# A change to a kernel

A Trainium2 kernel in raw Bass for eight cores. Each change is traced through the code before it is run; then its result is given, and at the end why.

## The reference

~~~python
import jax, jax.numpy as jnp
from jax import lax
import numpy as np
D_MODEL = 1024
BATCH = 2
SEQ = 8192
DEPTH = 2
N_META = 16
CONV_WIDTH = 3
N_HEADS = 16
HEAD_DIM = 64
N_KV_HEADS = 4
Q_PER_KV = N_HEADS // N_KV_HEADS
WINDOW = 128
BLOCK = 128
ROPE_THETA = 10000.0
N_GROUPS = 4
EXPERTS_PER_GROUP = 8
N_EXPERTS = N_GROUPS * EXPERTS_PER_GROUP
TOP_K = 2
D_EXPERT = 256
N_A_LAYERS = DEPTH // 2
N_B_LAYERS = DEPTH - N_A_LAYERS
NORM_EPS = 1e-5
NEG_INF = -1e30
kernel_name = "yoco_shortconv_swa_sink_hier_moe"
def rms_norm(x, g):
    xf = x.astype(jnp.float32)
    y = xf * lax.rsqrt(jnp.mean(xf * xf, axis=-1, keepdims=True) + NORM_EPS)
    return (y * g.astype(jnp.float32)).astype(x.dtype)
def rope(x, pos):
    half = HEAD_DIM // 2
    inv_freq = ROPE_THETA ** (-jnp.arange(half, dtype=jnp.float32) / half)
    ang = pos.astype(jnp.float32)[:, None] * inv_freq[None, :]
    cos = jnp.cos(ang)[None, :, None, :]
    sin = jnp.sin(ang)[None, :, None, :]
    xf = x.astype(jnp.float32)
    x1, x2 = xf[..., :half], xf[..., half:]
    out = jnp.concatenate([x1 * cos - x2 * sin, x2 * cos + x1 * sin], axis=-1)
    return out.astype(x.dtype)
def short_conv_mixer(xn, w_in, conv_w, w_out):
    gate_b, gate_c, v = jnp.split(xn @ w_in, 3, axis=-1)
    u = gate_c * v
    L = u.shape[1]
    up = jnp.pad(u, ((0, 0), (CONV_WIDTH - 1, 0), (0, 0)))
    conv = up[:, 0:L] * conv_w[0]
    for i in range(1, CONV_WIDTH):
        conv = conv + up[:, i:i + L] * conv_w[i]
    return (gate_b * conv) @ w_out
def _to_blocks(t, pad):
    widths = [(0, 0), (pad, 0)] + [(0, 0)] * (t.ndim - 2)
    t = jnp.pad(t, widths)
    return t.reshape((t.shape[0], t.shape[1] // BLOCK, BLOCK) + t.shape[2:])
def _band(tb):
    widths = [(0, 0), (1, 0)] + [(0, 0)] * (tb.ndim - 2)
    prev = jnp.pad(tb[:, :-1], widths)
    return jnp.concatenate([prev, tb], axis=2)
def shared_kv(h, kv_norm_g, w_kv, pos):
    B, L, _ = h.shape
    pad = (-L) % BLOCK
    k, v = jnp.split(rms_norm(h, kv_norm_g) @ w_kv, 2, axis=-1)
    k = rope(k.reshape(B, L, N_KV_HEADS, HEAD_DIM), pos)
    v = v.reshape(B, L, N_KV_HEADS, HEAD_DIM)
    return _band(_to_blocks(k, pad)), _band(_to_blocks(v, pad))
def sliding_window_attention(xn, w_q, w_o, sinks, k_band, v_band, pos):
    B, L, _ = xn.shape
    pad = (-L) % BLOCK
    n_blk = (L + pad) // BLOCK
    q = rope((xn @ w_q).reshape(B, L, N_HEADS, HEAD_DIM), pos)
    q = _to_blocks(q, pad).reshape(B, n_blk, BLOCK, N_KV_HEADS, Q_PER_KV, HEAD_DIM)
    s = jnp.einsum('bnqkgd,bnjkd->bnkgqj', q, k_band,
                   preferred_element_type=jnp.float32) * (HEAD_DIM ** -0.5)
    qi = jnp.arange(BLOCK)[:, None]
    kj = jnp.arange(2 * BLOCK)[None, :]
    diff = qi - kj + BLOCK
    band = (diff >= 0) & (diff < WINDOW)
    kpos = (jnp.arange(n_blk)[:, None] - 1) * BLOCK + kj - pad
    valid = band[None] & (kpos >= 0)[:, None, :]
    s = jnp.where(valid[None, :, None, None], s, NEG_INF)
    sink = jnp.broadcast_to(
        sinks.astype(jnp.float32).reshape(1, 1, N_KV_HEADS, Q_PER_KV, 1, 1),
        s.shape[:-1] + (1,))
    p = jax.nn.softmax(jnp.concatenate([s, sink], axis=-1), axis=-1)[..., :-1]
    o = jnp.einsum('bnkgqj,bnjkd->bnqkgd', p.astype(v_band.dtype), v_band)
    o = o.reshape(B, n_blk * BLOCK, N_HEADS * HEAD_DIM)[:, pad:]
    return o @ w_o
def hierarchical_moe(xn, rg_w, rg_b, re_w, re_b, w_gate, w_up, w_down):
    shape = xn.shape
    t = xn.reshape(-1, shape[-1])
    T = t.shape[0]
    g_logits = (t @ rg_w + rg_b).astype(jnp.float32)
    g_idx = jnp.argmax(g_logits, axis=-1)
    g_w = jnp.take_along_axis(jax.nn.softmax(g_logits, axis=-1), g_idx[:, None], axis=-1)
    e_logits = (t @ re_w + re_b).astype(jnp.float32).reshape(T, N_GROUPS, EXPERTS_PER_GROUP)
    e_sel = jnp.take_along_axis(e_logits, g_idx[:, None, None], axis=1)[:, 0]
    top_v, top_i = lax.top_k(e_sel, TOP_K)
    top_w = jax.nn.softmax(top_v, axis=-1) * g_w
    expert_id = g_idx[:, None] * EXPERTS_PER_GROUP + top_i
    combine = jnp.sum(jax.nn.one_hot(expert_id, N_EXPERTS, dtype=jnp.float32)
                      * top_w[..., None], axis=1).astype(t.dtype)
    out = jnp.zeros_like(t)
    for e in range(N_EXPERTS):
        hdn = jax.nn.silu(t @ w_gate[e]) * (t @ w_up[e])
        out = out + (hdn * combine[:, e:e + 1]) @ w_down[e]
    return out.reshape(shape)
def setup_inputs(seed: int = 0) -> dict:
    key = jax.random.key(seed)
    ks = jax.random.split(key, 21)
    D, F, E, G = D_MODEL, D_EXPERT, N_EXPERTS, N_GROUPS
    nrm = lambda k, s, sc: jax.random.normal(k, s, jnp.float32) * sc
    gain = lambda k, s: 1.0 + 0.02 * jax.random.normal(k, s, jnp.float32)
    return {
        "x": nrm(ks[0], (BATCH, SEQ, D), 1.0),
        "meta_tokens": nrm(ks[1], (N_META, D), 1.0),
        "conv_norm_g": gain(ks[2], (N_A_LAYERS, D)),
        "conv_w_in": nrm(ks[3], (N_A_LAYERS, D, 3 * D), D ** -0.5),
        "conv_w": nrm(ks[4], (N_A_LAYERS, CONV_WIDTH, D), CONV_WIDTH ** -0.5),
        "conv_w_out": nrm(ks[5], (N_A_LAYERS, D, D), D ** -0.5),
        "kv_norm_g": gain(ks[6], (D,)),
        "w_kv": nrm(ks[7], (D, 2 * N_KV_HEADS * HEAD_DIM), D ** -0.5),
        "attn_norm_g": gain(ks[8], (N_B_LAYERS, D)),
        "w_q": nrm(ks[9], (N_B_LAYERS, D, N_HEADS * HEAD_DIM), D ** -0.5),
        "w_o": nrm(ks[10], (N_B_LAYERS, N_HEADS * HEAD_DIM, D), (N_HEADS * HEAD_DIM) ** -0.5),
        "sinks": nrm(ks[11], (N_B_LAYERS, N_HEADS), 0.5),
        "ffn_norm_g": gain(ks[12], (DEPTH, D)),
        "router_group_w": nrm(ks[13], (DEPTH, D, G), D ** -0.5),
        "router_group_b": nrm(ks[14], (DEPTH, G), 0.01),
        "router_expert_w": nrm(ks[15], (DEPTH, D, E), D ** -0.5),
        "router_expert_b": nrm(ks[16], (DEPTH, E), 0.01),
        "w_gate": nrm(ks[17], (DEPTH, E, D, F), D ** -0.5),
        "w_up": nrm(ks[18], (DEPTH, E, D, F), D ** -0.5),
        "w_down": nrm(ks[19], (DEPTH, E, F, D), F ** -0.5),
        "final_norm_g": gain(ks[20], (D,)),
    }
def reference(x, meta_tokens, conv_norm_g, conv_w_in, conv_w, conv_w_out, kv_norm_g, w_kv,
              attn_norm_g, w_q, w_o, sinks, ffn_norm_g, router_group_w, router_group_b,
              router_expert_w, router_expert_b, w_gate, w_up, w_down, final_norm_g):
    B = x.shape[0]
    meta = jnp.broadcast_to(meta_tokens.astype(x.dtype)[None], (B, N_META, x.shape[-1]))
    h = jnp.concatenate([meta, x], axis=1)
    pos = jnp.arange(h.shape[1], dtype=jnp.int32)
    k_band, v_band = None, None
    for layer in range(DEPTH):
        if layer < N_A_LAYERS:
            i = layer
            h = h + short_conv_mixer(rms_norm(h, conv_norm_g[i]), conv_w_in[i], conv_w[i], conv_w_out[i])
        else:
            j = layer - N_A_LAYERS
            if j == 0:
                k_band, v_band = shared_kv(h, kv_norm_g, w_kv, pos)
            h = h + sliding_window_attention(rms_norm(h, attn_norm_g[j]), w_q[j], w_o[j], sinks[j],
                                             k_band, v_band, pos)
        h = h + hierarchical_moe(rms_norm(h, ffn_norm_g[layer]), router_group_w[layer],
                                 router_group_b[layer], router_expert_w[layer], router_expert_b[layer],
                                 w_gate[layer], w_up[layer], w_down[layer])
    h = rms_norm(h, final_norm_g)
    return h[:, N_META:]
~~~

## The kernel

This version passes the check below. Parts that the changes do not touch are left out, as marked.

~~~python
import numpy as np
from contextlib import ExitStack
import concourse.bass as bass
import concourse.mybir as mybir
from concourse.bass_utils import run_bass_kernel_spmd
F32 = mybir.dt.float32
BF16 = mybir.dt.bfloat16
ALU = mybir.AluOpType
AF = mybir.ActivationFunctionType
AX = mybir.AxisListType
I32 = mybir.dt.int32
U16 = mybir.dt.uint16
D = 1024
NCH = 8
# ... lines 15 to 18 left out
TT = HALO + OWN
NKV = TT - 2
NKB = NKV // 128
NE = 32
EPS = 1e-5
TW = 256
CAP = 160
OVROWS = 2048
NSLOT = 32 * CAP + 16 * OVROWS
def n_overflow(T):
    top = -(-(T - CAP) // 128)
    best = 0
    for k in range(1, 33):
        if k * (CAP + 1) > 2 * T:
            break
        best = max(best, min(k + (2 * T - k * (CAP + 1)) // 128, k * top))
    return best
CST = {}
NCST = 0
for _k, _n in (("base", 32), ("rest", 32), ("delta", 32), ("turn", 32), ("w4", 4), ("w32", 32), ("thr", 16), ("j", 40), ("i32", 32), ("one32", 32),
               ("p", 1)):
    CST[_k] = (NCST, _n)
    NCST += _n
NOV = [n_overflow(TT - 2), n_overflow(OWN)]
ALONE = 2
CONV_TILES = [(0, 130)] + [(HALO + TW * k, TW) for k in range(OWN // TW)]
TILES = [[(2, 128)] + [(HALO + TW * k, TW) for k in range(OWN // TW)], [(HALO + TW * k, TW) for k in range(OWN // TW)]]
NT0 = len(CONV_TILES)
class Eng:
    def __init__(self, eng, start):
        self.eng = eng
        self.start = start
        self.seen = {}
    def wait_ge(self, sem, n):
        n += self.start.get(sem.name, 0) if n > 0 else 0
        if n > self.seen.get(sem.name, 0):
# ... lines 55 to 61 stand in the diff
        return nc.dram_tensor(name, list(shape), dt, kind="ExternalInput").ap()
    xT_d = din("xT", [D, TT])
    gains_d = din("gains", [128, 6, 8])
    ident_d = din("ident", [128, 128])
    w_in_d = din("w_in", [8, 128, 3 * D])
    cw_d = din("cw", [128, 8, 3])
    w_out_d = din("w_out", [D, D])
    wk_d = din("wk", [128, 2048])
    wv_d = din("wv", [128, 2048])
    wq_d = din("wq", [128, 8192])
    wo_d = din("wo", [128, 8192])
    sinkrow_d = din("sinkrow", [2, 1024])
    esc_d = din("esc", [128, 2])
    mask_d = din("mask", [128, 256])
    cos_d = din("cos", [128, NKV])
    sin_d = din("sin", [128, NKV])
    kbias_d = din("kbias", [128, 3 * NKB])
    wr_d = din("wr", [2, D, 36])
    rb_d = din("rb", [2, 128, 36])
    wcat_d = [din("wcat%d" % l, [NE * 128, 6144]) for l in range(2)]
    cst_d = din("cst", [128, NCST])
    triu_d = din("triu", [128, 128])
    outT = nc.dram_tensor("outT", [D, OWN], F32, kind="ExternalOutput").ap()
    xs = nc.dram_tensor("xs", [NSLOT, D], U16).ap()
    ys = nc.dram_tensor("ys", [NSLOT, D], I32).ap()
    wb_d = [nc.dram_tensor("wb%d" % l, [NE * 128, 6144], BF16).ap() for l in range(2)]
    with ExitStack() as es:
        made, spare, start = {}, [], {}
        def S(name):
            if name not in made:
                fresh = name.rstrip("0123456789") in SOFT or not spare
                made[name] = es.enter_context(nc.semaphore(name)) if fresh else spare.pop()
            return made[name]
        def retire(names, n):
            for name in names:
                sem = made.pop(name)
# ... lines 98 to 112 left out
        def sb(stack, name, shape, dt):
            nsb[0] += 1
            return stack.enter_context(nc.sbuf_tensor("sb%d_%s" % (nsb[0], name), list(shape), dt))
# ... lines 116 to 120 left out
        ps = es.enter_context(nc.psum_tensor("psb", [128, 4096], F32))
# ... lines 122 to 131 left out
        arena = sb(es, "arena", [128, 4, 6144], BF16)
        flat = arena[:, :, :].rearrange("p a b -> p (a b)")
# ... lines 134 to 152 left out
        SEQS = []
        for l in range(2):
            seq, done = [], 0
            for e in range(NE):
                seq.append(("m", e))
                late, of = e - ALONE + 2, NE - ALONE
                want = (late * NOV[l] + of - 1) // of if late > 0 else 0
                while done < min(want, NOV[l]):
                    seq.append(("o", done))
                    done += 1
            SEQS.append(seq)
# ... lines 164 to 183 left out
        def gm(l, e):
            return e + NE * l
        def go(l, j):
            return j + NOV[0] * l
        nbar = [0]
        def barrier(waits, table=None):
# ... lines 190 to 195 left out
            if table is not None:
                overflow_dve(table)
# ... lines 198 to 202 left out
        def SS_pe(sq, bank, n, lo, hi):
            for c in range(lo, hi):
                mm = nc.tensor.matmul(ph(bank, 0, n), lhsT=onesb[:], rhs=sq[:, c, :n], start=(c == 0), stop=(c == NCH - 1))
            return mm
# ... lines 207 to 266 left out
        def dispatch_pe(l, d, i, B):
# ... lines 268 to 277 left out
            elif i == g["route"]:
# ... lines 279 to 281 left out
                for b in range(nb):
                    for c in range(NCH):
                        pe.wait_ge(S("x32"), 8 * D_ + c + 1)
                        mm = nc.tensor.matmul(ps[:, 3584 + 64 * b:3584 + 64 * b + 36], lhsT=B["x32"][:, c, 128 * b:128 * b + 128], rhs=B["wr"][:, c, :],
                                              start=(c == 0), stop=(c == NCH - 1))
                mm.then_inc(S("logits"), 1)
# ... lines 288 to 293 left out
            elif i == g["place"]:
# ... lines 295 to 301 left out
                for b in range(nb):
                    mm = nc.tensor.matmul(ps[:, base + 64:base + 96], lhsT=ones1[:], rhs=B["selb"][:, b, :], start=(b == 0), stop=(b == nb - 1))
                mm.then_inc(S("place"), 1)
        def rows_pe(l, d, b, B):
            pe.wait_ge(S("xnb"), 2 * tile_id(l, d) + 2)
            pv = ps[:, 3584:4096].bitcast(BF16)
            for c in range(NCH):
                mm = nc.tensor.transpose(out=pv[:, c * 128:(c + 1) * 128], in_=B["xnb"][:, c, 128 * b:128 * b + 128], identity=identb[:])
            mm.then_inc(S("rowsT"), 1)
# ... lines 311 to 413 left out
        def overflow_dve(l):
            J = NOV[l]
            room = arena[:, 3, :].bitcast(F32)
            le, lc = room[:, 800:800 + 32 * J], room[:, 800 + 32 * J:800 + 64 * J]
            O, at = {}, 512
            for k, n in (("nov", 32), ("cum", 32), ("ej", J), ("cp", J), ("bj", J), ("cn", J), ("ri", J), ("iv", J)):
                O[k] = room[:, at:at + n]
                at += n
            O["g"] = room[:, 0:512].rearrange("p (e x) -> p e x", e=32)
            le = le.rearrange("p (j x) -> p j x", j=J)
            lc = lc.rearrange("p (j x) -> p j x", j=J)
            jr = c_j[:, 0:J]
            def V(ins):
                nrv[0] += 1
                ins.then_inc(S("rv"), 1)
                dve.wait_ge(S("rv"), nrv[0])
            jx = lambda ap: ap.unsqueeze(2).to_broadcast([128, J, 32])
            xj = lambda ap: ap.unsqueeze(1).to_broadcast([128, J, 32])
            V(nc.vector.tensor_tensor(out=O["g"], in0=cnt[l][:].unsqueeze(2).to_broadcast([128, 32, 16]),
                                      in1=c_thr.unsqueeze(1).to_broadcast([128, 32, 16]), op=ALU.is_gt))
            V(nc.vector.tensor_reduce(out=O["nov"], in_=O["g"], axis=AX.X, op=ALU.add))
            V(nc.vector.tensor_tensor_scan(out=O["cum"], data0=c_one32, data1=O["nov"], initial=0.0, op0=ALU.mult, op1=ALU.add))
            V(nc.vector.tensor_tensor(out=le, in0=xj(O["cum"]), in1=jx(jr), op=ALU.is_le))
            V(nc.vector.tensor_reduce(out=O["ej"], in_=le, axis=AX.X, op=ALU.add))
            V(nc.vector.tensor_tensor(out=lc, in0=le, in1=xj(O["cum"]), op=ALU.mult))
            V(nc.vector.tensor_reduce(out=O["cp"], in_=lc, axis=AX.X, op=ALU.max))
            V(nc.vector.tensor_tensor(out=O["bj"], in0=jr, in1=O["cp"], op=ALU.subtract))
            V(nc.vector.tensor_tensor(out=le, in0=xj(c_i32), in1=jx(O["ej"]), op=ALU.is_equal))
            V(nc.vector.tensor_tensor(out=lc, in0=le, in1=xj(cnt[l][:]), op=ALU.mult))
            V(nc.vector.tensor_reduce(out=O["cn"], in_=lc, axis=AX.X, op=ALU.add))
            V(nc.vector.tensor_scalar(out=O["ri"], in0=O["bj"], scalar1=128.0, scalar2=c_p, op0=ALU.mult, op1=ALU.add))
            V(nc.vector.scalar_tensor_tensor(out=O["iv"], in0=O["cn"], scalar=-float(CAP), in1=O["ri"], op0=ALU.add, op1=ALU.is_le))
            V(nc.vector.tensor_scalar(out=O["iv"], in0=O["iv"], scalar1=float(1 << 20), scalar2=float(32 * CAP), op0=ALU.mult, op1=ALU.add))
            V(nc.vector.scalar_tensor_tensor(out=O["iv"], in0=O["ej"], scalar=float(OVROWS), in1=O["iv"], op0=ALU.mult, op1=ALU.add))
            V(nc.vector.tensor_tensor(out=O["iv"], in0=O["iv"], in1=O["ri"], op=ALU.add))
            V(nc.vector.tensor_scalar(out=O["ri"], in0=O["ri"], scalar1=-2.0, scalar2=float(-15 * OVROWS - 1), op0=ALU.mult, op1=ALU.add))
            V(nc.vector.scalar_tensor_tensor(out=O["ri"], in0=O["ej"], scalar=16.0, in1=O["ri"], op0=ALU.is_ge, op1=ALU.mult))
            V(nc.vector.tensor_tensor(out=O["iv"], in0=O["iv"], in1=O["ri"], op=ALU.add))
# ... lines 452 to 459 stand in the diff
            nc.gpsimd.dma_start(out=wb_d[l][e * 128:(e + 1) * 128, :], in_=wcat_d[l][e * 128:(e + 1) * 128, :]).then_inc(S("cp%d%d" % (l, i % 4)), 16)
        def load_w(l, e):
            g = gm(l, e)
            nc.gpsimd.dma_start(out=arena[:, g % 3, :], in_=wcat_d[l][e * 128:(e + 1) * 128, :]).then_inc(S("w%d" % (g % 3)), 16)
        def load_copied(l, e):
            g, i = gm(l, e), COPIED[l].index(e)
            sp.wait_ge(S("cp%d%d" % (l, i % 4)), 16 * (i // 4 + 1))
            nc.sync.dma_start(out=arena[:, g % 3, :], in_=wb_d[l][e * 128:(e + 1) * 128, :]).then_inc(S("wc%d" % (g % 3)), 16)
        def weights_at(l, e):
            g = gm(l, e)
            mine = [x for x in range(g + 1) if x % 3 == g % 3 and (x % NE in COPIED[x // NE]) == (e in COPIED[l])]
            return "wc%d" % (g % 3) if e in COPIED[l] else "w%d" % (g % 3), 16 * len(mine)
        nc.gpsimd.dma_start(out=h[:, :, x_cols(0)], in_=xT3[:, :, x_cols(0)]).then_inc(S("x0"), 16)
        nc.gpsimd.dma_start(out=triu[:], in_=triu_d[:]).then_inc(S("triu"), 16)
        nc.sync.dma_start(out=gains[:], in_=gains_d[:]).then_inc(S("consts"), 16)
        nc.sync.dma_start(out=ident[:], in_=ident_d[:]).then_inc(S("consts"), 16)
        nc.sync.dma_start(out=cst[:], in_=cst_d[:]).then_inc(S("consts"), 16)
        dve.wait_ge(S("consts"), 48)
        nc.vector.tensor_copy(out=identb[:], in_=ident[:])
        nc.vector.memset(ones1[:], 1.0)
        nc.vector.memset(onesb[:], 1.0 / D)
        nc.vector.memset(epsb[:], EPS)
        nc.vector.memset(cnt[0][:], 0.0)
        nc.vector.memset(cnt[1][:], 0.0).then_inc(S("made"), 1)
        pe.wait_ge(S("triu"), 16)
        for e in (pe, act, dve):
            e.wait_ge(S("made"), 1)
            e.wait_ge(S("consts"), 48)
        def phase_conv():
            with ExitStack() as st:
                w_out = sb(st, "w_out", [128, NCH, D], BF16)
                cw = sb(st, "cw", [128, 8, 3], F32)
                zrow = sb(st, "zrow", [128, D], BF16)
                rstd = sb(st, "rstdA", [128, TW], F32)
                xn = [sb(st, "xnA%d" % i, [128, NCH, TW], BF16) for i in range(2)]
                gcs = [sb(st, "gcs%d" % i, [128, TW], F32) for i in range(2)]
# ... lines 496 to 502 left out
                def wcol(j, c, part):
                    a = (j % 2) * 3072 + (c * 3 + part) * 128
                    return arena[:, j // 2, a:a + 128]
# ... lines 506 to 509 left out
                def conv_pool():
                    for j in range(8):
                        if j == 1:
                            nc.gpsimd.dma_start(out=h[:, :, x_cols(1)], in_=xT3[:, :, x_cols(1)]).then_inc(S("x1"), 16)
                        nc.gpsimd.dma_start(out=arena[:, j // 2, (j % 2) * 3072:(j % 2) * 3072 + 3072], in_=w_in_d[j]).then_inc(S("win%d" % j), 16)
# ... lines 515 to 522 left out
                    for k in range(STEPS):
                        for d in range(NT0):
                            dispatch_pool(0, d, k - 8 * (d + 1) - 7, B)
                        if k >= 12 and k % 4 == 0 and (k - 12) // 4 < len(COPIED[0]):
                            pool.wait_ge(S("jval"), min(k, NS))
                            copy_w(0, (k - 12) // 4)
                        if k == NS - 1:
                            for e in range(3):
                                pool.wait_ge(S("jval"), NS - 8 + 2 * e + 2)
                                load_w(0, e)
                def J_pe(s):
# ... lines 534 to 539 left out
                    for part, (bank, half) in enumerate(((bA, 0), (bA, 1), (bB, 0))):
                        if part == 2:
                            pe.wait_ge(S("u"), s - 1)
                        for c in range(NCH):
                            mm = nc.tensor.matmul(ph(bank, half, n), lhsT=wcol(j, c, part), rhs=xn[ti % 2][:, c, :n],
                                                  start=(c == 0), stop=(c == NCH - 1))
                        if part:
                            mm.then_inc(S(("jgate", "jval")[part - 1]), 1)
                def WOUT_pe(d, o):
# ... lines 549 to 552 left out
                    for jo in (2 * o, 2 * o + 1):
                        for c in range(NCH):
                            mm = nc.tensor.matmul(ph(4 + o % 2, jo % 2, n), lhsT=w_out[:, c, jo * 128:(jo + 1) * 128], rhs=y[d % 2][:, c, :n],
                                                  start=(c == 0), stop=(c == NCH - 1))
                    mm.then_inc(S("wo"), 1)
                def SSA_pe(ti, half):
# ... lines 559 to 561 left out
                    mm = SS_pe(xn[ti % 2], 6, CONV_TILES[ti][1], 4 * half, 4 * half + 4)
                    if half:
                        mm.then_inc(S("ssA"), 1)
# ... lines 565 to 698 left out
        def phase_moe(l):
            with ExitStack() as st:
                T2 = CAP - 128
                J = NOV[l]
                seq = SEQS[l]
                K = len(seq)
                G0 = len(SEQS[0]) * l
                wov = sb(st, "wov", [128, 6144], BF16)
                xo = [sb(st, "xo%d" % i, [128, D], BF16) for i in range(5)]
# ... lines 708 to 716 left out
                def w_of(kind, i):
                    if kind == "m":
                        return arena[:, gm(l, i) % 3, :]
                    return arena[:, 3, :] if go(l, i) % 2 == 0 else wov[:, :]
                def wait_weights(kind, i):
# ... lines 722 to 724 left out
                    else:
                        pe.wait_ge(S("wo%d" % (go(l, i) % 2)), 16 * (go(l, i) // 2 + 1))
# ... lines 727 to 729 left out
                        gh = e // 4 + 8 * l
                        sp.wait_ge(S("turn"), turn_id[("h", l, e // 4 - 2)] + 1 if e >= 8 else 0)
                        nc.sync.dma_start(out=xh[gh % 2][:].bitcast(U16), in_=xs[4096 + e * T2:4096 + e * T2 + 128, :]).then_inc(S("xh%d" % (gh % 2)), 16)
                    sp.wait_ge(S("turn"), turn_id[("m", l, e - 3)] + 1 if e >= 3 else 0)
                    nc.sync.dma_start(out=xg[g % 3][:].bitcast(U16), in_=xs[e * 128:(e + 1) * 128, :]).then_inc(S("xg%d" % (g % 3)), 16)
                def moe_sp():
                    for q in range(2):
                        sp.wait_ge(S("sc%d" % q), sc_count(q, NKB + 16 * l))
                    for e in range(3):
                        load_x(e)
                    for k in range(K):
                        for kk in (0, 1, 2, 3) if k == 0 else (k + 3,):
                            if kk < K and seq[kk][0] == "m" and seq[kk][1] + 3 < NE:
                                load_x(seq[kk][1] + 3)
                        kind, i = seq[k]
                        if kind == "m":
                            g = gm(l, i)
                            sp.wait_ge(S("ymc"), g + 1)
                            nc.sync.dma_start(out=ys[i * 128:(i + 1) * 128, :], in_=ym[g % 2][:].bitcast(I32)).then_inc(S("ym%d" % (g % 2)), 16)
                            if i + 3 < NE and i + 3 in COPIED[l]:
                                sp.wait_ge(S("down"), G0 + k + 1)
                                load_copied(l, i + 3)
                            sp.wait_ge(S("y67"), G0 + k + 1)
                            nc.sync.dma_start(out=ys[4096 + i * T2:4096 + (i + 1) * T2, :], in_=yh[g % 2][:].bitcast(I32)).then_inc(S("yh%d" % (g % 2)), 16)
                def load_xo(j):
                    g = go(l, j)
                    pool.wait_ge(S("turn"), turn_id[("o", l, j - 5)] + 1 if j >= 5 else 0)
                    gather(xo[g % 5][:].bitcast(U16), o_rx[l][:, j:j + 1], xs[:], NSLOT - 1).then_inc(S("xo%d" % (g % 5)), 16)
                def load_wo(j):
                    g = go(l, j)
                    pool.wait_ge(S("down"), unit_o[(l, j - 2)] + 1 if j >= 2 else 0)
                    if j == 0 and len(COPIED[l]) == NE:
                        for q in range(4):
                            pool.wait_ge(S("cp%d%d" % (l, q)), 16 * (NE // 4))
                    gather(w_of("o", j), o_rw[l][:, j:j + 1], (wb_d if len(COPIED[l]) == NE else wcat_d)[l][:], NE * 128 - 1).then_inc(S("wo%d" % (g % 2)), 16)
                def moe_pool():
# ... lines 766 to 779 stand in the diff
                                load_xo(seq[kk][1] + 5)
# ... lines 781 to 792 stand in the diff
                        pool.wait_ge(S("down"), max(unit_m[(0, 29)], unit_o[(0, NOV[0] - 1)]) + 1)
                        nc.gpsimd.dma_start(out=flat[:, 16384:18432], in_=wk_d[:]).then_inc(S("wk"), 16)
                        nc.gpsimd.dma_start(out=flat[:, 18432:20480], in_=wv_d[:]).then_inc(S("wv"), 16)
                def turn_pe(t, src):
                    n = turn_id[t]
                    if n >= 2:
                        name, v = turn_free[n - 2]
                        pe.wait_ge(S(name), v)
                    pv = ps[:, (n % 2) * 512:(n % 2) * 512 + 512].bitcast(BF16)
                    for c in range(NCH):
                        mm = nc.tensor.transpose(out=pv[:, c * 128:(c + 1) * 128], in_=src[:, c * 128:(c + 1) * 128], identity=identb[:])
                    mm.then_inc(S("turn"), 1)
                def XT_pe(k):
                    kind, i = seq[k]
                    if kind == "o":
                        g = go(l, i)
                        pe.wait_ge(S("xo%d" % (g % 5)), 16 * (g // 5 + 1))
                        turn_pe(("o", l, i), xo[g % 5])
                        return
                    if i % 4 == 0:
                        gh = i // 4 + 8 * l
                        pe.wait_ge(S("xh%d" % (gh % 2)), 16 * (gh // 2 + 1))
                        turn_pe(("h", l, i // 4), xh[gh % 2])
                    g = gm(l, i)
                    pe.wait_ge(S("xg%d" % (g % 3)), 16 * (g // 3 + 1))
                    turn_pe(("m", l, i), xg[g % 3])
                def x_of(kind, i):
                    return (xT[gm(l, i) % 5], CAP) if kind == "m" else (xU[go(l, i) % 3], 128)
                def GU_pe(k):
                    kind, i = seq[k]
                    G = G0 + k
                    x_, n = x_of(kind, i)
                    w_ = w_of(kind, i)
                    wait_weights(kind, i)
                    if kind == "m":
                        pe.wait_ge(*free_of(("h", l, i // 4)))
                    pe.wait_ge(*free_of((kind, l, i)))
                    pe.wait_ge(S("sil"), G)
                    for q in range(4):
# ... lines 832 to 834 left out
                        for c in range(NCH):
                            col = (q // 2) * 2048 + c * 256 + f * 128
                            mm = nc.tensor.matmul(ps[:, bank * 512 + f * n:bank * 512 + (f + 1) * n], lhsT=w_[:, col:col + 128], rhs=x_[:, c, 0:n],
                                                  start=(c == 0), stop=(c == NCH - 1))
                        if f:
                            mm.then_inc(S(("gate", "up")[q // 2]), 1)
# ... lines 841 to 843 left out
                def DN_pe(k):
                    kind, i = seq[k]
                    G = G0 + k
# ... lines 847 to 849 left out
                    for (a, b, bank) in parts:
# ... lines 851 to 854 left out
                        for f in range(2):
                            for half in range(2):
                                col = 4096 + f * 1024 + half * 512
                                mm = nc.tensor.matmul(ps[0:b - a, (bank + half) * 512:(bank + half + 1) * 512], lhsT=hd[G % 2][:, f, a:b],
                                                      rhs=w_[:, col:col + 512], start=(f == 0), stop=(f == 1))
                        mm.then_inc(S("down128" if bank == 4 else "down"), 1)
                def moe_pe():
# ... lines 862 to 865 left out
                    for k in range(K):
                        if k + 1 < K:
                            GU_pe(k + 1)
                        if k + 3 < K:
                            XT_pe(k + 3)
                        DN_pe(k)
                def XT_act(k):
                    kind, i = seq[k]
# ... lines 874 to 880 left out
                def GU_act(k):
                    kind, i = seq[k]
                    G = G0 + k
# ... lines 884 to 888 left out
                def DN_act(k):
                    kind, i = seq[k]
                    G = G0 + k
                    act.wait_ge(S("down"), G + 1)
# ... lines 893 to 896 left out
                    else:
                        g = go(l, i)
                        act.wait_ge(S("yo%d" % (g % 2)), 16 * (g // 2))
                        nc.scalar.activation(out=yo[g % 2][:], in_=ps[:, 3072:4096], func=AF.Copy).then_inc(S("y67"), 1)
                def moe_act():
                    XT_act(0)
                    XT_act(1)
                    GU_act(0)
                    XT_act(2)
                    for k in range(K):
                        if k + 1 < K:
                            GU_act(k + 1)
                        if k + 3 < K:
                            XT_act(k + 3)
                        DN_act(k)
                def XT_dve(k):
                    kind, i = seq[k]
                    if kind == "o":
                        n = turn_id[("o", l, i)]
                        dve.wait_ge(S("turn"), n + 1)
                        dve.wait_ge(S("up"), unit_o[(l, i - 3)] + 1 if i >= 3 else 0)
                        nc.vector.tensor_copy(out=xU[go(l, i) % 3][:], in_=ps[:, (n % 2) * 512:(n % 2) * 512 + 512].bitcast(BF16).rearrange("p (c x) -> p c x", c=NCH)
                                              ).then_inc(S("xt_dve"), 1)
                    elif i % 4 == 0:
                        n = turn_id[("h", l, i // 4)]
                        pv = ps[:, (n % 2) * 512:(n % 2) * 512 + 512].bitcast(BF16).rearrange("p (c x) -> p c x", c=NCH)
                        dve.wait_ge(S("turn"), n + 1)
                        for r in range(4):
                            dve.wait_ge(S("up"), unit_m[(l, i + r - 5)] + 1 if i + r >= 5 else 0)
                            nc.vector.tensor_copy(out=xT[gm(l, i + r) % 5][:, :, 128:CAP], in_=pv[:, :, 32 * r:32 * r + 32]).then_inc(S("xt_dve"), 1)
                def GU_dve(k):
                    kind, i = seq[k]
                    G = G0 + k
                    n = CAP if kind == "m" else 128
                    dve.wait_ge(S("up"), G + 1)
                    dve.wait_ge(S("sil"), G + 1)
                    dve.wait_ge(S("down"), G - 1)
                    nc.vector.tensor_tensor(out=hd[G % 2][:, :, 0:n], in0=ps[:, 1536:1536 + 2 * n].rearrange("p (f x) -> p f x", f=2),
                                            in1=sil[G % 2][:, :, 0:n], op=ALU.mult).then_inc(S("hd"), 1)
                def DN_dve(k):
                    kind, i = seq[k]
                    if kind == "m":
                        g = gm(l, i)
                        dve.wait_ge(S("down128"), g + 1)
                        dve.wait_ge(S("ym%d" % (g % 2)), 16 * (g // 2))
                        nc.vector.tensor_copy(out=ym[g % 2][:], in_=ps[:, 2048:3072]).then_inc(S("ymc"), 1)
                def moe_dve():
                    XT_dve(0)
                    XT_dve(1)
                    GU_dve(0)
                    XT_dve(2)
                    for k in range(K):
                        if k + 1 < K:
                            GU_dve(k + 1)
                        if k + 3 < K:
                            XT_dve(k + 3)
                        DN_dve(k)
                moe_sp()
                moe_pool()
                moe_pe()
                moe_act()
                moe_dve()
                barrier(ys_landed(l))
        def ys_landed(l):
            nm, no = NE * (l + 1), NOV[0] + (NOV[1] if l else 0)
            return [("%s%d" % (w, p), 16 * ((n + 1 - p) // 2)) for w, n in (("ym", nm), ("yh", nm), ("yo", no)) for p in range(2)]
        def phase_stream():
            with ExitStack() as st:
                tiles = TILES[0]
                NT = len(tiles)
                R = 6
                wq3 = flat[:, 0:8192].rearrange("p (c d) -> p c d", c=NCH)
                wo3 = flat[:, 8192:16384].rearrange("p (c d) -> p c d", c=NCH)
                wk3 = flat[:, 16384:18432].rearrange("p (c d) -> p c d", c=NCH)
                wv3 = flat[:, 18432:20480].rearrange("p (c d) -> p c d", c=NCH)
                x32 = flat[:, 20480:24576].bitcast(F32).rearrange("p (c x) -> p c x", c=NCH)
                y1 = [sb(st, "y1_%d" % i, [128, D], F32) for i in range(2)]
                y2 = [sb(st, "y2_%d" % i, [128, D], F32) for i in range(2)]
                cs = [sb(st, "cs%d" % i, [128, 2, TW], BF16) for i in range(2)]
                kvalid = sb(st, "kvalid", [128, 3, NKB], F32)
                esc = sb(st, "esc", [128, 2], F32)
                mask = sb(st, "mask", [128, 256], BF16)
                tab = [sb(st, "tab%d" % i, [128, 1024], BF16) for i in range(2)]
                KA = sb(st, "KA", [128, R * 128], BF16)
                KB = sb(st, "KB", [128, R * 128], BF16)
                Vc = sb(st, "Vc", [128, 4, 4, 128], BF16)
# ... lines 983 to 989 left out
                OT = [sb(st, "OT%d" % i, [128, NCH, TW], BF16) for i in range(2)]
                PT = [sb(st, "PT%d" % i, [128, 1024], BF16) for i in range(3)]
# ... lines 992 to 1049 left out
                def XQ_pool(ti, hf):
                    n = tiles[ti][1]
                    pool.wait_ge(S("proj"), last_rope(ti - 1) + 1)
                    pool.wait_ge(S("xh"), 2 * ti + hf + 1)
                    for c in range(hf * 4, hf * 4 + 4):
                        nc.gpsimd.tensor_scalar(out=xq[:, c, :n], in0=x32[:, c, :n], scalar1=gains[:, 3, c:c + 1], scalar2=None,
                                                op0=ALU.mult).then_inc(S("xq"), 1)
                def stream_pool():
                    gather_y(0)
                    gather_y(1)
                    load_cs(0)
                    load_cs(1)
                    nc.gpsimd.dma_start(out=mask[:], in_=mask_d[:]).then_inc(S("tab"), 16)
                    for i in range(2):
                        nc.gpsimd.dma_start(out=flat[:, 4096 * i:4096 * i + 4096], in_=wq_d[:, 4096 * i:4096 * i + 4096]).then_inc(S("wq"), 16)
                    for i in range(2):
                        nc.gpsimd.dma_start(out=flat[:, 8192 + 4096 * i:12288 + 4096 * i], in_=wo_d[:, 4096 * i:4096 * i + 4096]).then_inc(S("woa"), 16)
                    for k in range(STEPS):
                        for ti in tiles_at(k, 10):
                            t0, n = tiles[ti]
                            r0 = ring((t0 - 2) // 128)
                            rope_pool(ti, k_rope(ti), KA[:, r0 * 128:r0 * 128 + n], KB[:, r0 * 128:r0 * 128 + n])
                            if ti == 0:
                                load_cs(2)
                        for ti, i in part_at(k, 12, 4):
                            n = tiles[ti][1]
                            rope_pool(ti, q_rope(ti, i), QA[ti % 2][:, i, :n], QB[ti % 2][:, i, :n])
                            if i == 3:
                                load_cs(ti + 2)
                        for ti in range(NT):
                            for b in blocks(ti):
                                if k == 8 * ti + 2 * (b - blk_of(0, ti)) + 3:
                                    gather_y(b + 2)
                        for ti, hf in part_at(k, 7, 2, 0):
                            XH_pool(ti, hf)
                        for ti, hf in part_at(k, 9, 2):
# ... lines 1086 to 1093 stand in the diff
                    nc.sync.dma_start(out=esc[:], in_=esc_d[:]).then_inc(S("tab2"), 16)
                    for i in range(2):
                        nc.sync.dma_start(out=es32[i], in_=sinkrow_d[i:i + 1, :]).then_inc(S("tab2"), 16)
                    nc.sync.dma_start(out=B["wr"][:], in_=wr_d[1].rearrange("(c p) f -> p c f", p=128)).then_inc(S("rw1"), 16)
                    nc.sync.dma_start(out=B["rb"][:], in_=rb_d[1]).then_inc(S("rw1"), 16)
                    sp.wait_ge(S("oproj"), 4 * (NT - 1))
                    sp.wait_ge(S("proj"), last_rope(NT - 1) + 1)
                    sp.wait_ge(S("vproj"), NT)
                    for e in range(3):
                        load_copied(1, e)
                def ones_blocks(kb):
                    return (kb < 5) + (kb < 7)
                def v_reads(b):
                    return 2 * b + 2 + sum(ones_blocks(x) for x in range(b))
                def v_done(b):
                    return v_reads(b) + ones_blocks(b)
                def wait_bank4(u):
                    name, v = bank4[u - 1] if u else ("rmul", 0)
                    pe.wait_ge(S(name), v)
                bank4 = []
                use4 = {}
                for k in range(STEPS):
                    for ti in tiles_at(k, 10):
                        use4[("k", ti)] = len(bank4)
                        bank4.append(("rmul", 4 * k_rope(ti) + 4))
                    for ti in tiles_at(k, 11):
                        use4[("v", ti)] = len(bank4)
                        bank4.append(("vcopy", v_reads(blocks(ti)[-1])))
                    for ti, i in part_at(k, 12, 4):
                        use4[("q", ti, i)] = len(bank4)
                        bank4.append(("rmul", 4 * q_rope(ti, i) + 4))
                def PROJ_pe(ti, w3, x_, col):
                    n = tiles[ti][1]
                    for half in range(2):
                        for c in range(NCH):
                            mm = nc.tensor.matmul(ph(4, half, n), lhsT=w3[:, c, col + half * 128:col + half * 128 + 128], rhs=x_[:, c, :n],
                                                  start=(c == 0), stop=(c == NCH - 1))
                    mm.then_inc(S("proj"), 1)
                def VPROJ_pe(ti):
# ... lines 1133 to 1135 left out
                    for b in blocks(ti):
                        bi = b - blk_of(0, ti)
                        for c in range(NCH):
                            mm = nc.tensor.matmul(ph(4, bi), lhsT=xk[:, c, 128 * bi:128 * bi + 128], rhs=wv3[:, c, :],
                                                  start=(c == 0), stop=(c == NCH - 1))
                    mm.then_inc(S("vproj"), 1)
                def SC_pe(ti, s):
# ... lines 1143 to 1149 left out
                    for n_, (K_, Q_) in enumerate(((KA, QA), (KB, QB))):
                        for m in range(2):
                            gs = slice(32 * (g0 + m), 32 * (g0 + m) + 32)
                            mm = nc.tensor.matmul(psum[m][:, :].rearrange("p (i x) -> p i x", i=4), lhsT=K_[gs, r * 128:r * 128 + 128],
                                                  rhs=Q_[q][gs, :, 128 * qb:128 * qb + 128], start=(n_ == 0), stop=(n_ == 1))
                    mm.then_inc(S("score"), 1)
                def PV_pe(ti, v):
                    V_ = unit(ti, v)
# ... lines 1158 to 1164 left out
                    for kbi, lhs in enumerate((Vp[:, (cur - 1) % 6, g, :], Vc[:, cur % 4, g, :])):
                        mm = nc.tensor.matmul(psum[bank][:, :], lhsT=lhs, rhs=PT[(2 * (V_ // 2) + kbi) % 3][:, (v % 2) * 512:(v % 2) * 512 + 512],
                                              start=(kbi == 0), stop=(kbi == 1))
                    mm.then_inc(S("pv"), 1)
                def OPROJ_pe(ti, o):
# ... lines 1170 to 1173 left out
                    for jo in (2 * o, 2 * o + 1):
                        for c in range(NCH):
                            mm = nc.tensor.matmul(ph(5, jo % 2, n), lhsT=wo3[:, c, jo * 128:(jo + 1) * 128], rhs=OT[ti % 2][:, c, :n],
                                                  start=(c == 0), stop=(c == NCH - 1))
                    mm.then_inc(S("oproj"), 1)
                def ZADD_pe(ti, b, hf):
# ... lines 1180 to 1182 left out
                    for c4 in range(4):
                        c = hf * 4 + c4
                        mm = nc.tensor.transpose(out=psum[6][:, c4 * 128:(c4 + 1) * 128], in_=y1[b % 2][:, c * 128:(c + 1) * 128], identity=ident[:])
                    mm.then_inc(S("zt"), 1)
# ... lines 1187 to 1229 left out
                def PV_act(ti, v):
                    V_ = unit(ti, v)
# ... lines 1232 to 1257 left out
                def stream_act():
# ... lines 1259 to 1263 left out
                    for k in range(STEPS):
# ... lines 1265 to 1274 left out
                        for ti in tiles_at(k, 7):
                            act.wait_ge(S("xh"), 2 * ti)
                            RS_act("K", ti, rstd, 6, tiles[ti][1])
# ... lines 1278 to 1284 left out
                        for ti in tiles_at(k, 5):
# ... lines 1286 to 1289 left out
                            SQ_act("K", xk, t0, n, 0, NCH)
# ... lines 1291 to 1372 left out
        def phase_final():
            with ExitStack() as st:
# ... lines 1375 to 1433 left out
                def final_pe():
                    for k in range(STEPS):
                        b = k - 2
                        if 0 <= b < NB:
                            pe.wait_ge(S("fmix"), b + 1)
                            pe.wait_ge(S("fadd"), 2 * (b - 3) + 2)
                            for c in range(NCH):
                                bank = 2 * (b % 3) + c // 4
                                mm = nc.tensor.transpose(out=ps[:, bank * 512 + (c % 4) * 128:bank * 512 + (c % 4) * 128 + 128],
                                                         in_=y1[b % AHEAD][:, c * 128:(c + 1) * 128], identity=ident[:])
                            mm.then_inc(S("fturn"), 1)
# ... lines 1445 to 1496 left out
def prep_shared(inp):
    f = lambda a: np.ascontiguousarray(a, dtype=np.float32)
    S = {}
# ... lines 1500 to 1527 left out
    for l in range(2):
        wg = inp["w_gate"][l].reshape(NE, 8, 128, 256).transpose(0, 2, 1, 3).reshape(NE * 128, 2048)
        wu = inp["w_up"][l].reshape(NE, 8, 128, 256).transpose(0, 2, 1, 3).reshape(NE * 128, 2048)
        wd = inp["w_down"][l].reshape(NE, 2, 128, D).transpose(0, 2, 1, 3).reshape(NE * 128, 2048)
# ... lines 1532 to 1540 left out
    down = e32 >= 16
    put("turn", np.where(down, -2.0, 0.0)[None])
    first = 32 * CAP + np.where(down, (e32 - 16) * OVROWS + OVROWS - 1 + CAP, e32 * OVROWS - CAP)
# ... lines 1544 to 1575 left out
def kernel(**inputs):
    inp = {k: np.asarray(v) for k, v in inputs.items()}
    S = prep_shared(inp)
# ... lines 1579 to 1586 left out
    res = run_bass_kernel_spmd(_NC_CACHE["nc"], in_maps, core_ids=list(range(8)))
# ... lines 1588 to 1592 left out
~~~

## The check

Each version is built for the chip and then run in the instruction-level simulator with its race detector on. The run must end, and the outputs must be finite and agree with the reference within bounds. A version can fail by a data race, a semaphore race, a deadlock, NaN or inf, wrong values, a read of memory that it has not written, or a refusal by the build. The simulator fills memory that was never written with NaN and refuses most reads of bytes that still belong to an earlier tile. The race detector takes semaphore waits and drains, with what follows from them, as order. Queue order serves between TensorE's matmuls and transposes, except in the row-tile case below; on another engine it does not order a compute instruction's write after an earlier compute instruction's read, whatever the distance. It also counts as data races, when nothing orders them, two engines on one PSUM bank and 32-partition quadrant, reads included; two matmuls from different row tiles of one tiling mode into one bank and quadrant; and two Pool instructions in which different Q7 cores both read or both write the same 16 partitions, the cores being counted from each operand's start partition. A wait on an engine's compute instruction covers its earlier compute instructions. Most reads of SBUF or PSUM bytes last written under another tensor's name are refused, padding included.

## Change 1, to the kernel above

~~~diff
--- before.py
+++ after.py
@@ -55,7 +55,7 @@
             self.seen[sem.name] = n
             self.eng.wait_ge(sem, n)
 SOFT = {"x", "win", "wout", "zero", "sc", "cp", "w", "xo", "wo", "yo", "wk", "wv", "ya", "yb", "cs", "tab", "wq", "woa", "fy"}
-COPIED = [list(range(3, NE, 2)), list(range(NE))]
+COPIED = [list(range(3, NE, 2)), [0, 1, 2] + list(range(3, NE, 2))]
 def build_program():
     nc = bass.Bass("TRN2", target_bir_lowering=False)
     def din(name, shape, dt=F32):
@@ -452,8 +452,6 @@
             V(nc.vector.tensor_copy(out=o_rx[l][:], in_=O["iv"]))
             V(nc.vector.tensor_scalar(out=O["ri"], in0=O["ej"], scalar1=128.0, scalar2=c_p, op0=ALU.mult, op1=ALU.add))
             nc.vector.tensor_copy(out=o_rw[l][:], in_=O["ri"]).then_inc(S("table"), 1)
-            dve.wait_ge(S("table"), 2 * l + 1)
-            nc.vector.memset(arena[:, 3, :], 0.0).then_inc(S("table"), 1)
         def copy_w(l, i):
             e = COPIED[l][i]
             pool.wait_ge(S("cp%d%d" % (l, i % 4)), 16 * (i // 4))
@@ -766,14 +764,15 @@
                     for q in range(2):
                         pool.wait_ge(S("sc%d" % q), sc_count(q, NKB + 16 * l))
                     for i in range(5):
-                        nc.gpsimd.memset(xo[i][:], 0.0)
-                    nc.gpsimd.memset(wov[:], 0.0).then_inc(S("cleared"), 1)
+                        mm = nc.gpsimd.memset(xo[i][:], 0.0)
+                    mm.then_inc(S("cleared"), 1)
                     pool.wait_ge(S("cleared"), l + 1)
-                    pool.wait_ge(S("table"), 2 * l + 2)
+                    pool.wait_ge(S("table"), l + 1)
                     for j in range(5):
                         load_xo(j)
                     for j in range(2):
                         load_wo(j)
+                    late = 0
                     for k in range(K):
                         for kk in (0, 1, 2, 3) if k == 0 else (k + 3,):
                             if kk < K and seq[kk][0] == "o" and seq[kk][1] + 5 < J:
@@ -781,12 +780,18 @@
                         kind, i = seq[k]
                         if kind == "m":
                             if i + 3 < NE and i + 3 not in COPIED[l]:
-                                pool.wait_ge(S("down"), G0 + k + 1)
-                                load_w(l, i + 3)
+                                if k + 1 < K and seq[k + 1][0] == "o" and seq[k + 1][1] + 2 < J:
+                                    late = i + 3
+                                else:
+                                    pool.wait_ge(S("down"), G0 + k + 1)
+                                    load_w(l, i + 3)
                         else:
                             g = go(l, i)
                             if i + 2 < J:
                                 load_wo(i + 2)
+                            if late:
+                                load_w(l, late)
+                                late = 0
                             pool.wait_ge(S("y67"), G0 + k + 1)
                             scatter(ys[:], o_rx[l][:, i:i + 1], yo[g % 2][:].bitcast(I32), NSLOT - 1).then_inc(S("yo%d" % (g % 2)), 16)
                     if l == 0:
@@ -1086,8 +1091,8 @@
                             XQ_pool(ti, hf)
                         for d in range(NT - 1):
                             dispatch_pool(1, d, k - 8 * (d + 1) - 34, B)
-                        for i in range(NE):
-                            if k == 12 + 13 * i // 5:
+                        for i in range(len(COPIED[1])):
+                            if k == 12 + 13 * i // 3:
                                 copy_w(1, i)
                 def stream_sp():
                     nc.sync.dma_start(out=kvalid[:], in_=kbias_d.rearrange("p (v b) -> p v b", v=3)).then_inc(S("tab2"), 16)
~~~

### Trace

1. The diff, hunk by hunk.
 - `COPIED[1]` goes from all 32 experts to `[0, 1, 2]` plus odd 3..31. This touches `wb_d[1]`, the semaphores `cp1q`, `wc*`, `w*`, and the branch `len(COPIED[l]) == NE`.
 - `overflow_dve` loses its wait on `table` and `memset(arena[:, 3, :], 0.0)`. `table` now counts one per layer.
 - `moe_pool` loses `memset(wov[:], 0.0)`. The increment of `cleared` moves to the fifth `xo` memset, and the table wait becomes `l + 1`.
 - `moe_pool` gains `late`, which puts off some `load_w` calls until after the next overflow unit's `load_wo`.
 - `stream_pool` copies 18 experts at `12 + 13 * i // 3` instead of 32 at `12 + 13 * i // 5`.

2. Copies of layer 1. The list is 3 + 15 = 18 long. The last copy is at step 12 + 13*17//3 = 85, where the old last one was at 12 + 13*31//5 = 92, so the last copy is not later. `load_copied(1, 17)` has index 10 and waits on `cp12` for 16*(10//4+1) = 48. Indices 2, 6 and 10 give exactly that, and `copy_w` waits for the previous one on the same semaphore. The counts agree.

3. Which weights come how in layer 1? `stream_sp` loads e = 0, 1, 2 through `load_copied`, all in the list. In `moe_sp` odd `i + 3` goes by `load_copied`; in `moe_pool` even ones go by `load_w`. `weights_at` counts per slot and per way over both layers, so `w*` includes layer 0's loads. Whether the omitted retire calls drop `w0..w2` after layer 0 cannot be read from the printed lines; no finding is based on it.

4. `load_wo` in layer 1 now takes `wcat_d[1]`, fp32 into bf16. That is a casting gather on the Pool queue, which the Trainium skill ties to software descriptor generation, and layer 0 uses the same form. The skipped `cp` wait went with `wb_d`, which is no longer the source. Legal.

5. `late`: does a put-off load still wait for its slot's readers? For unit k = ("m", i) followed by ("o", x) with x + 2 < J, the next trip calls `load_wo(x + 2)`, which waits `down >= unit_o[(l, x)] + 1`. That unit comes after the main one on PE, so unit i's down matmul is covered by the wait on a later TensorE instruction. Then `load_w(l, late)` overwrites slot `gm % 3`, which is that of unit i. The order holds. Does it close a cycle? `load_w(l, i+3)` is needed by unit i + 3, after o x in the sequence, and o x needs weights loaded by `load_wo(x)`, already issued. No cycle.

6. `table` and `cleared`. The last increment in `overflow_dve` is on the copy to `o_rw`, one per layer, so `l + 1` is right. Each earlier step is followed by `dve.wait_ge(S("rv"), nrv[0])`, so scratch use in `arena[:, 3, :]` is over before Pool's gather writes there. The fifth memset's semaphore covers the earlier four Pool memsets. These waits close.

7. What did the removed memsets guarantee? They wrote every byte of the two overflow weight slots. `w_of("o", i)` is `arena[:, 3, :]` when `go` is even, else `wov`. The remaining writer is `gather(w_of("o", j), o_rw..., NE * 128 - 1)`. The question is whether that gather writes every row for j = 0 and 1.

8. The index by hand. `cum` is the inclusive sum of overflow blocks, and `ej` counts the experts with `cum <= j`. For j at or beyond the total of real blocks, `ej = 32`, so `o_rw = 32*128 + p = 4096 + p`. The bound passed is 32*128 - 1 = 4095. All 128 rows are out of bounds and are not fetched. The body of `gather` is left out, but `iv`, which gets `1 << 20` for invalid rows against `NSLOT - 1`, and the kept zeroing of `xo` both depend on skipped rows.

9. How many real blocks exist? Taking 2048 own positions and a 128 halo, NOV[0] = 33 by `n_overflow(2176)`: k = 3 gives min(3 + 3869//128, 48) = 33. That is a worst case. Average load is 2*2176/32 = 136 in layer 0 and 128 in layer 1, with a spread near 12, against CAP = 160. Layer 0 expects under one overflowing expert on an ordinary core; layer 1 almost none. A core at a sequence start may have more from padding if it is routed, but the eight cores do not all do so. So on most cores total < 2.

10. Are the empty units run? `seq` is static: m0, then for e = 1 `want = (33 + 29)//30 = 2`, so m1, o0, o1, and so on up to o32. `GU_pe` and `DN_pe` contain no condition on the count. `wait_weights` waits on `wo1` for 16, which a fully skipped gather is still expected to raise. Then `nc.tensor.matmul(... lhsT=w_[:, col:col + 128] ...)` reads `wov` for o1.

11. What lies in `wov` then? It is made by `sb(st, "wov", [128, 6144], BF16)` inside `phase_moe`, anew per layer, after the conv or stream phase's stack. With total < 2 in layer 0, neither j = 1 nor any later odd j writes it. Its bytes are unwritten, or were written under a conv tile's name. In layer 1 `go(1, 0) = 33` is odd, so o0 itself uses `wov`, with layer 1 expecting no overflow on nearly every core. Zero rows in `xo` do not help, since the read itself is refused, and NaN times zero is NaN.

12. The other slot. `arena[:, 3, :]` is written in conv (w_in, j = 6 and 7), so layer 0's read has an owner under the same name. But DVE scratch stays there as fp32. For ej = 32 the final `iv` is 2^20 + 39935 - (128*bj + p); at bj = 24, p = 0..15, its low half has exponent bits all ones, a bf16 inf or NaN, at gate column about 1530. With total 0, o0 can yield NaN in PSUM. In layer 1 the x32 leftovers give the same hazard. Those results go to `scatter` rows out of bounds, so they need not reach an output.

13. Ranking. The waits, deferred load and copies hold. Not closed is the read of `wov` by overflow units without real blocks: certain on ordinary cores, in layer 0 and again in layer 1. The first refusal expected is a read of memory never written or still another tensor's, with NaN on the way as the nearest alternative.

Verdict before the run: it reads memory that it has not written, or goes out of bounds (chance of passing: 6 in 100).

### Result

The version produced NaN or inf.

~~~text
NonfiniteError: sb150_wov has 22 nan elements, 0.13427734375%
~~~

## Trying a fix

Steps 8 and 11 found this: 22 NaN at 0.13427734375% is 22 of 16384, one 128 by 128 `lhsT` slice of `sb150_wov`, thus leftover bytes. Row indices 4096 + p are skipped. In-range weight rows must fill both slots (`arena[:, 3, :]`: step 12) without the removed memsets.

~~~diff
--- before.py
+++ after.py
@@ -451,5 +451,6 @@
             V(nc.vector.tensor_tensor(out=O["iv"], in0=O["iv"], in1=O["ri"], op=ALU.add))
             V(nc.vector.tensor_copy(out=o_rx[l][:], in_=O["iv"]))
-            V(nc.vector.tensor_scalar(out=O["ri"], in0=O["ej"], scalar1=128.0, scalar2=c_p, op0=ALU.mult, op1=ALU.add))
+            V(nc.vector.scalar_tensor_tensor(out=O["ri"], in0=O["ej"], scalar=32.0, in1=O["ej"], op0=ALU.is_ge, op1=ALU.subtract))
+            V(nc.vector.tensor_scalar(out=O["ri"], in0=O["ri"], scalar1=-128.0, scalar2=c_p, op0=ALU.mult, op1=ALU.add))
             nc.vector.tensor_copy(out=o_rw[l][:], in_=O["ri"]).then_inc(S("table"), 1)
         def copy_w(l, i):
~~~

The first line yields minus ej, or minus 31 for ej = 32, so an empty unit fetches expert 31 and its last row is 4095, within the bound. Every gather fills its slot with finite weights, while `o_rx`, already stored, still sends empty results out of bounds. The added step waits on `rv` like the others. The main remaining risk is a second fault in layer 1, where the counts of `w0` to `w2` may meet a left-out retire call. Chance of passing: 77 in 100.

The patched version passed the check.

The run confirms that in-range rows keep `wov` finite, and the same line serves `arena[:, 3, :]`; it was not run on a chip. It cures the fault and leaves both memsets out. It gives up the skipped weight fetch: an empty unit now gathers expert 31. The feared retire count did not show. `xo` still rests on its kept memset.

## Why change 1 failed

The deciding rule comes from the code and the message: a bounds-checked gather that skips its rows leaves its slot as it was, so a unit that runs anyway needs a slot already written with finite values, or an index that stays in range. Before the change the memsets of `wov` and `arena[:, 3, :]` protected these reads.

On a chip (not run) only the checker objects, likely: empty units' scatter rows lie far above `NSLOT - 1` = 37887, and later groups begin with `start`. The bodies of `gather` and `scatter` are left out.

The trace in hindsight. Steps 7, 8, 10 and 11 decided it, though the announced form, a refused read, was not what came.

Step 11, "the read itself is refused", and step 13, "The first refusal expected", are false: the run reported NaN elements in `wov`. Step 11's "unwritten" branch does not fit either, since then all 16384 would be NaN.

Recounted and right: 33 blocks, `go(1, 0)` = 33, 2^20 + 39935, column 1530.

Step 12's second hazard, slot 3, was not shown by the run; in the patched version the gather overwrites that slot too. The patched version keeps the copy list and `late`, so the doubt of step 3 closes in the simulator. Step 9's load per core was an estimate; steps 8 and 12 leaned on unseen `gather` and `scatter`.

To carry over. When a change drops a memset from a buffer that a bounds-checked gather fills, compute the index of an empty unit: if all its rows are skipped, the unit still computes and no earlier gather has filled the slot, the memset was what kept leftover bytes out of the read.
